# A change to a kernel

A Trainium2 kernel in raw Bass. Each change is traced through the code before it is run; then its result is given, and at the end why.

## The inputs

From the reference program:

~~~python
D_MODEL = 2048
BATCH = 1
SEQ = 256
DEPTH = 1
DEC_BATCH = 8
DEC_SEQ = 4
PAST_LEN = 2048
PAGE_SIZE = 128
N_HEADS = 16
N_KV_HEADS = 4
HEAD_DIM = 64
Q_GROUP = N_HEADS // N_KV_HEADS
ATTN_WIDTH = N_HEADS * HEAD_DIM
KV_WIDTH = N_KV_HEADS * HEAD_DIM
WINDOW = 128
ATTN_BLOCK = 128
ROPE_THETA = 10000.0
POOL_WINDOWS = (2, 4, 8, 16)
N_POOL_GROUPS = 4
POOL_WIDTH = D_MODEL // 2
POOL_GROUP = POOL_WIDTH // N_POOL_GROUPS
POOL_OUT_GROUP = D_MODEL // N_POOL_GROUPS
POOL_HIST = max(POOL_WINDOWS) - 1
IN_WIDTH = ATTN_WIDTH + 2 * KV_WIDTH + POOL_WIDTH + 2 * D_MODEL
PEER_HEADS = 8
N_KEYS = 128
N_EXPERTS = N_KEYS * N_KEYS
D_KEY = 256
HALF_KEY = D_KEY // 2
PEER_TOPK = 16
PEER_CHUNK = 128
ALPHA = (2.0 * DEPTH) ** 0.25
BETA = (8.0 * DEPTH) ** -0.25
LN_EPS = 1e-5
NEG_INF = -1e30
kernel_name = 'hybrid_pool_swa_peer_decode_step'
_drawn_inputs = setup_inputs
def setup_inputs(seed: int = 0) -> dict:
    key = jax.random.key(seed)
    ks = jax.random.split(key, 24)
    f32 = jnp.float32
    buf = min(WINDOW, PAST_LEN)
    nrm = lambda k, shape, scale: jax.random.normal(k, shape, f32) * scale
    return {
        'x_prompt': nrm(ks[0], (BATCH, SEQ, D_MODEL), 1.0),
        'x_sample': nrm(ks[1], (DEC_BATCH, DEC_SEQ, D_MODEL), 1.0),
        'cache_k': nrm(ks[2], (DEC_BATCH, buf, N_KV_HEADS, HEAD_DIM), 1.0),
        'cache_v': nrm(ks[3], (DEC_BATCH, buf, N_KV_HEADS, HEAD_DIM), 1.0),
        'state_pool': nrm(ks[4], (DEC_BATCH, POOL_HIST, POOL_WIDTH), 1.0),
        'w_in': nrm(ks[5], (D_MODEL, IN_WIDTH), D_MODEL ** -0.5),
        'b_in': nrm(ks[6], (IN_WIDTH,), 0.02),
        'attn_sinks': nrm(ks[7], (N_HEADS,), 0.5),
        'w_attn_br': nrm(ks[8], (ATTN_WIDTH, D_MODEL), ATTN_WIDTH ** -0.5),
        'w_pool': nrm(ks[9], (N_POOL_GROUPS, POOL_GROUP, POOL_OUT_GROUP), POOL_GROUP ** -0.5),
        'pool_scale': 1.0 + nrm(ks[10], (N_POOL_GROUPS, POOL_OUT_GROUP), 0.1),
        'w_out': nrm(ks[11], (D_MODEL, D_MODEL), BETA * D_MODEL ** -0.5),
        'ln1_g': 1.0 + nrm(ks[12], (D_MODEL,), 0.02),
        'ln1_b': nrm(ks[13], (D_MODEL,), 0.02),
        'w_query': nrm(ks[14], (D_MODEL, PEER_HEADS * D_KEY), D_MODEL ** -0.5),
        'sub_keys': nrm(ks[15], (PEER_HEADS, 2, N_KEYS, HALF_KEY), HALF_KEY ** -0.5),
        'peer_u': nrm(ks[16], (N_EXPERTS, D_MODEL), D_MODEL ** -0.5),
        'peer_v': nrm(ks[17], (N_EXPERTS, D_MODEL), BETA),
        'ln2_g': 1.0 + nrm(ks[18], (D_MODEL,), 0.02),
        'ln2_b': nrm(ks[19], (D_MODEL,), 0.02),
    }
def setup_inputs(seed=0):
    import zlib
    import numpy as np
    out = dict(_drawn_inputs(seed))
    spreads = {}
    factors = {'b_in': 2.763, 'attn_sinks': 8.0, 'ln2_g': 2.841, 'ln2_b': 2.912}
    for name, (base, spread) in spreads.items():
        noise = np.random.default_rng([zlib.crc32(name.encode()), seed]).standard_normal(out[name].shape)
        drawn = base * np.exp(spread * noise) if base else spread * noise
        out[name] = __import__('jax').numpy.asarray(drawn.astype(out[name].dtype))
    for name, factor in factors.items():
        out[name] = (out[name] * factor).astype(out[name].dtype)
    return out
~~~

## The kernel

This version passes the check below. Parts that the changes do not touch are left out, as marked.

~~~python
from contextlib import ExitStack
import numpy as np
import concourse.bass as bass
from concourse import mybir
F32 = mybir.dt.float32
F32R = mybir.dt.float32r
U32 = mybir.dt.uint32
ALU = mybir.AluOpType
ACT = mybir.ActivationFunctionType
AX_X = mybir.AxisListType.X
P = 128
D = 2048
# ... lines 13 to 15 left out
T = SEQ + NS
# ... lines 17 to 21 left out
PW = D // 2
# ... lines 23 to 27 left out
NEG = -1e30
SCALE = HD ** -0.5
KT = D // P
# ... lines 31 to 37 left out
_u = _o = 0
for _name, (_n, _k) in PHASES.items():
    UNIT0[_name], OUT0[_name] = _u, _o
    _u += _n
    _o += _n * _k
UNITS = _u
BLOCKS = 16
ACT_EV0 = {"u": 0, "kv": 8, "q": 12, "gates": 20, "query": 52, "peer_u": 68}
DVE_EV0 = {"pool": 0, "attn": 16, "out": 32, "peer_v": 48}
# ... lines 47 to 54 stand in the diff
TG = TOKS * 8
H_FIRST = 2
def h_pair(l):
    e = 2 * (l - H_FIRST)
    return range(e, e + 2) if 0 <= e < D // P else ()
FIRST_UNITS = 4
PIECES = 8
W8 = KT * P // PIECES
ROT = (0, 1, 3, 4)
# ... lines 64 to 67 left out
for _name, _n in (("ident", 128), ("cos", T), ("sin", T), ("mask", 2 * WIN), ("smask", WIN + 4 * NS),
# ... lines 69 to 74 left out
for _name, _n in (("b_in", 52), ("scale", 16), ("sink", 16), ("ssink", 4), ("g1", 16), ("b1", 16),
                  ("g2", 16), ("b2", 16)):
# ... lines 77 to 79 left out
def const_table():
# ... lines 81 to 83 left out
    put("ident", np.eye(P))
# ... lines 85 to 91 left out
    put("mask", np.where((j <= WIN + i) & (j > i), 0.0, NEG))
# ... lines 93 to 97 left out
    put("smask", np.concatenate([np.where(j > i, 0.0, NEG),
                                 np.where((new // DS == b) & (new % DS <= i), 0.0, NEG)], 1))
# ... lines 100 to 103 left out
class Tally:
    def __init__(self, sem):
        self.sem, self.base, self.k = sem, 0, 0
    def inc(self, instruction):
        instruction.then_inc(self.sem, 1)
# ... lines 109 to 116 left out
def layer(nc, xT, w_in, w_pool, w_attn, w_out, w_query, keysT, peer_u, peer_v, vecs, consts,
          kcT, vc, stT, k_nat, st_nat,
          yT, kT, vT, uT, us, k_shift, v_shift, st_shift):
    ctx = ExitStack()
    with ctx:
        def sb(name, shape, dt=F32):
            return ctx.enter_context(nc.sbuf_tensor(name, shape, dt))
        def sem(name):
            return ctx.enter_context(nc.semaphore(name))
# ... lines 126 to 130 left out
        R = sb("R", [P, KT, T])
# ... lines 132 to 136 left out
        ones = sb("ones", [P, P])
# ... lines 138 to 160 left out
        GG, o_front = carve(0, 32, T)
# ... lines 162 to 172 left out
        SIN = GG[:, 20:24, :].rearrange("p a t -> p (a t)").rearrange("p (a n) -> p a n", a=8)
        UOUT = GG[:, 30, 0:8 * NS]
        HOUT = GG[:, 31, 0:8 * HIST]
# ... lines 176 to 193 left out
        SQ = GG[:, 26:28, :]
        SUMF, SQF, FIRST, VAR, RS0 = (GG[:, n, :] for n in (22, 23, 24, 25, 28))
# ... lines 196 to 212 left out
        MEAN, o = carve(o, T)
# ... lines 214 to 219 left out
        ps = ctx.enter_context(nc.psum_tensor("ps", [P, 8, 512], F32))
        SB4 = ps[:, 2:6, :]
        SE = ps[:, 2:4, 0:2 * (WIN + NS)]
        TB = ps[:, 6, :]
        OB = ps[:, 7, :]
        SUM, SUMSQ = ps[:, 2, 0:T], ps[:, 5, 0:T]
        LNP = (OB[:, 0:T], ps[:, 2, 0:T])
        TMP, RSTD = ps[:, 5, 0:T], TB[:, 0:T]
# ... lines 228 to 233 stand in the diff
        def C(name):
            return cst[:, CONST[name][0]:CONST[name][1]]
        def V(name):
            return vec[:, VEC[name][0]:VEC[name][1]]
        loaded = [sem(f"half_loaded_{n}") for n in range(4)]
        hi_ready, lo_ready = sem("hi_ready"), sem("lo_ready")
        outs_done = sem("outs_done")
        ev_act, ev_dve = sem("evicted_by_act"), sem("evicted_by_dve")
        x_loaded = [sem(f"x_loaded_{n}") for n in range(8)]
        w_loaded = [[sem(f"first_w_loaded_{q}_{u}") for u in range(FIRST_UNITS)] for q in range(PIECES)]
        w0_hi, w0_lo = sem("first_w_hi"), sem("first_w_lo")
        vec_in = sem("vec_in")
        x_hi, x_lo = sem("x_hi_ready"), sem("x_lo_ready")
        consts_in, keys_cached, values_cached, sinks_in, state_in, keys_in, x_again = (
            sem(n) for n in ("consts_in", "keys_cached", "values_cached", "sinks_in", "state_in", "keys_in", "x_again"))
        d_split, k_rope, q_rope = sem("pooled_split"), sem("k_rotated"), sem("q_rotated")
        q_side = sem("sample_q_side_by_side")
        dve = sem("dve_order")
        v_turned, v_copied = sem("v_turned"), sem("v_copied")
        s_scores = sem("s_scores")
        s_sm, s_exp, s_prob = sem("s_shifted"), sem("s_exp"), sem("s_probs")
        s_pt, s_ptc, s_pv, s_oh, s_ol = (sem(n) for n in (
            "s_probs_turned", "s_probs_copied", "s_pv", "s_o_hi", "s_o_lo"))
        h_q, h_scores, h_sm, h_exp, h_prob = (sem(n) for n in (
            "h_q_staged", "h_scores", "h_shifted", "h_exp", "h_probs"))
        h_pt, h_ptc, h_pv, h_oh, h_ol = (sem(n) for n in (
# ... lines 260 to 267 stand in the diff
        gr_hi, gr_lo, gb_hi, gb_lo = (sem(n) for n in ("gr_hi", "gr_lo", "g_b_hi", "g_b_lo"))
        q_normed = sem("query_normed")
        sc_ev = sem("key_scores_copied")
        r_pe, r_exp_in, r_exp, r_idx = (sem(n) for n in (
            "route_pe", "route_shifted", "route_exp", "route_choices"))
        oh_ready, g_ev, g_stored = sem("onehots_ready"), sem("gates_evicted"), sem("gates_stored")
        a_stored = [sem("gelu_stored_0"), sem("gelu_stored_1")]
        blk_in = [sem("block_in_0"), sem("block_in_1")]
        act_ready, y_init = sem("gated_ready"), sem("y_init")
        stored, u_stored, kv_stored = sem("outputs_stored"), sem("u_stored"), sem("kv_stored")
        ones_set = sem("ones_set")
        u_rows, state_set = sem("u_rows_gathered"), sem("pool_state_set")
# ... lines 280 to 282 left out
        def bc(ap, axis, n):
            a = ap.unsqueeze(axis)
            shape = list(a.shape)
            shape[axis] = n
            return a.broadcast_to(shape)
        def block_piece(sp, b, s, n, i=None):
# ... lines 289 to 294 left out
            if n == 0 and i is not None:
                sp.wait_ge(act_ready, 8 * (2 * i + s + 1))
                for m in range(2):
                    sp.wait_ge(a_stored[m], 16 * (2 * i + s + 3) + 1)
            sp.dma_start(dst, src).then_inc(blk_in[s], 16)
        def gate_bank(j, t):
            return ps[:, 2 + 2 * (j % 2) + t // 2, 256 * (t % 2):256 * (t % 2) + 256].rearrange(
# ... lines 302 to 309 left out
        def tile_shifted(engine, n, e):
            if e < 4:
                engine.wait_ge(shifted, 4 * n + e + 1)
            else:
                engine.wait_ge(ev_dve, NORM_EV0[n] + e + 1)
        def norm_first(ve, own, link, n, take, scale):
            marks, done = {}, NORM_EV0[n]
            def centre(e):
                ve.wait_ge(ev_dve, done + e + 1)
                ve.scalar_tensor_tensor(out=R[:, e, :], in0=TB[:, 0:T], scalar=-float(KT // 2), in1=R[:, e, :],
                                        op0=ALU.mult, op1=ALU.add).then_inc(shifted, 1)
            def centre_ahead(e):
                marks[e] = own.inc(ve.scalar_tensor_tensor(
                    out=R[:, e, :], in0=TB[:, 0:T], scalar=-float(KT // 2) / scale, in1=R[:, e, :],
                    op0=ALU.mult, op1=ALU.add))
            def add_sum(e):
                tile_shifted(ve, n, e)
                if e == 0:
                    marks["sum"] = own.inc(ve.tensor_copy(SUM, R[:, e, :]))
                    return
                ve.wait_ge(dve, marks["sum"])
                if e < KT - 2:
                    marks["sum"] = own.inc(ve.tensor_tensor(SUM, SUM, R[:, e, :], ALU.add))
                else:
                    ve.tensor_tensor(SUMF, SUM, R[:, e, :], ALU.add).then_inc(ln_dve, 1)
            def add_square(e):
                ve.wait_ge(squared, KT * n + e + 1)
                if e == 0:
                    ve.tensor_copy(SUMSQ, SQ[:, 0]).then_inc(sq_added, 1)
                    return
                ve.wait_ge(sq_added, (KT - 2) * n + e)
                if e < KT - 2:
                    ve.tensor_tensor(SUMSQ, SUMSQ, SQ[:, e % 2], ALU.add).then_inc(sq_added, 1)
                else:
                    ve.tensor_tensor(SQF, SUMSQ, SQ[:, e % 2], ALU.add).then_inc(ln_dve, 1)
            def low(e):
                if n == 0:
                    ve.wait_ge(gr_hi, e + 1)
                    ve.scalar_tensor_tensor(out=bl[:, e, 0:T], in0=R[:, e, :], scalar=V("g1")[:, e:e + 1],
                                            in1=bh[:, e, 0:T].bitcast(F32), op0=ALU.mult, op1=ALU.subtract)\
# ... lines 350 to 356 left out
            ve.tensor_tensor(FIRST, R[:, 0, :], R[:, 1, :], ALU.add).then_inc(ln_dve, 1)
            for e in range(2, 4):
                take(e)
            ve.wait_ge(ln_pe, 3 * n + 1)
            for e in range(4):
                centre(e)
            for e in range(4, KT):
                if e > 6:
                    finish(e - 1)
                centre_ahead(e)
                ve.wait_ge(dve, marks[e])
                take(e)
                for f in {4: (0, 1), 5: (2, 3), 6: (4, 5)}.get(e, ()):
                    finish(f)
# ... lines 371 to 376 stand in the diff
                act.wait_ge(sq_added, (KT - 2) * n + e - 1)
            act.activation(SQ[:, e % 2], R[:, e, :], ACT.Square).then_inc(squared, 1)
            if n == 0:
                act.activation(bh[:, e, 0:T], R[:, e, :], ACT.Copy, scale=V("g1")[:, e:e + 1]).then_inc(gr_hi, 1)
        def norm_stats(ve, link):
            ve.wait_ge(ln_pe, 2)
            ve.tensor_copy(MEAN, LNP[0]).then_inc(ln_mean, 1)
            ve.wait_ge(ln_mean, 1)
            link(ve.tensor_tensor(VAR, LNP[0], MEAN, ALU.mult))
            ve.wait_ge(ln_pe, 3)
            ve.scalar_tensor_tensor(out=TMP, in0=LNP[1], scalar=EPS, in1=VAR, op0=ALU.add, op1=ALU.subtract)\
                .then_inc(ln_var, 1)
            ve.wait_ge(ln_sqrt, 1)
            link(ve.reciprocal(RSTD, VAR))
            link(ve.tensor_copy(RS0, RSTD))
            link(ve.tensor_tensor(VAR, RSTD, RS0, ALU.mult))
# ... lines 393 to 412 stand in the diff
            ve.wait_ge(ln_sqrt, 2)
            link(ve.reciprocal(RP, dev))
            link(ve.tensor_tensor(w, RP, var, ALU.mult))
# ... lines 416 to 439 stand in the diff
        def norm_c(pe, n):
            pe.wait_ge(ln_dve, 3 * n + 1)
            pe.matmul(TB[:, 0:T], ones[:, :], FIRST, start=True, stop=True).then_inc(ln_pe, 1)
        def norm_sums(pe):
            pe.wait_ge(ln_dve, 2)
            pe.matmul(LNP[0], ones[:, :], SUMF, start=True, stop=False)
            tile_shifted(pe, 0, KT - 1)
            pe.matmul(LNP[0], ones[:, :], R[:, KT - 1, :], start=False, stop=True).then_inc(ln_pe, 1)
            pe.wait_ge(ln_dve, 3)
            pe.matmul(LNP[1], ones[:, :], SQF, start=True, stop=False)
            pe.wait_ge(squared, KT)
            pe.matmul(LNP[1], ones[:, :], SQ[:, (KT - 1) % 2], start=False, stop=True).then_inc(ln_pe, 1)
        def last_sums(pe):
            def columns(k, a, start):
                for c in range(3):
# ... lines 455 to 473 stand in the diff
                out = HO[c][r, P * (g // 2):P * (g // 2) + P]
                for kb, pr in enumerate(probs):
                    last = pe.matmul(out, VN[:, kb, g * HD:g * HD + HD], pr[:, g, :],
                                     start=(kb == 0), stop=(kb == len(probs) - 1))
            return last
        @block.sync
        def _(sp):
            head_sinks = bc(vecs[0, VEC["sink"][0]:VEC["sink"][1]], 1, DS)
            def load(src, u0, i, j):
                for h in range(2):
                    sp.wait_ge(lo_ready, 2 * (u0 + j) + h - 3 + i * 4)
                    sp.dma_start(raw[:, j % 2, h * HU:h * HU + HU], src[:, h * HU:h * HU + HU])\
                        .then_inc(loaded[2 * (j % 2) + h], 16)
            def stream(src, u0, n, first=0):
                with sp.Fori(0, n // 2) as i:
                    for j in range(2):
                        load(src[first + 2 * i + j], u0, i, j)
            for q in range(PIECES):
                x, s = slice(2 * q, 2 * q + 2), slice(W8 * q, W8 * q + W8)
                sp.dma_start(R[:, x, :], xT[:, x, :]).then_inc(x_loaded[q], 16)
                for u in range(FIRST_UNITS):
                    sp.dma_start(first_w(u, raw, RAW2)[:, s], w_in[u, :, s]).then_inc(w_loaded[q][u], 16)
            sp.dma_start(vec[:, :], vecs).then_inc(vec_in, 16)
            for u in (4, 5):
                for h in range(2):
                    sp.wait_ge(w0_lo, FIRST_UNITS * (4 * h + 3) + u - 3)
                    sp.dma_start(raw[:, u % 2, h * HU:h * HU + HU], w_in[u, :, h * HU:h * HU + HU])\
                        .then_inc(loaded[2 * (u % 2) + h], 16)
            sp.dma_start(cst[:, :], consts).then_inc(consts_in, 16)
            sp.dma_start(SIN, stT).then_inc(state_in, 16)
            stream(w_in, 6, 18, first=6)
            sp.wait_ge(d_split, PG)
            sp.wait_ge(u_stored, 32)
            sp.wait_ge(q_rope, 2)
            sp.dma_start(KC[:, :, :, 0:WIN], kcT).then_inc(keys_cached, 16)
            sp.dma_start(VC, vc).then_inc(values_cached, 16)
            for odd in range(2):
                sp.dma_start(SS[64 * odd:64 * odd + 64, 0:1], head_sinks, allow_slow_non_contiguous=True)\
                    .then_inc(sinks_in, 16)
            stream(w_in, 24, 28, first=24)
# ... lines 514 to 516 left out
            sp.wait_ge(h_pv, 2 * QG)
            sp.wait_ge(kv_stored, 32)
            sp.dma_start(R[:, :, :], xT).then_inc(x_again, 16)
            stream(w_out, UNIT0["out"], 8)
            sp.wait_ge(ev_dve, DVE_EV0["attn"] + KT)
            sp.dma_start(SK, keysT).then_inc(keys_in, 16)
            stream(w_out, UNIT0["out"] + 8, 8, first=8)
            stream(w_query, UNIT0["query"], 16)
            stream(peer_u, UNIT0["peer_u"], (BLOCKS - 1) * 8)
            sp.wait_ge(g_stored, 64 * WITH + 65)
            for n in range(2):
                sp.wait_ge(a_stored[n], 33)
            for j in range(8):
                load(peer_u[(BLOCKS - 1) * 8 + j], UNIT0["peer_u"] + (BLOCKS - 1) * 8, 0, j)
                block_piece(sp, j // 4, j // 4, j % 4)
            with sp.Fori(0, BLOCKS // 2 - 1) as i:
                for s in range(2):
                    for j in range(8):
                        load(peer_v[16 * i + 8 * s + j], UNIT0["peer_v"] + 8 * s, 8 * i, j)
# ... lines 536 to 548 stand in the diff
                pool.wait_ge(hi_ready, mark)
                s = slice(h * HU, h * HU + HU)
                pool.tensor_tensor(wl[:, j, s], raw[:, j, s], wh[:, j, s].bitcast(F32),
                                   ALU.subtract).then_inc(lo_ready, 1)
            def lower(i, j):
                for h in range(2):
                    lower_half(j, h, 4 * i + 2 * j + h + 1)
            pool.wait_ge(w0_lo, FIRST_UNITS * PIECES)
            pool.sem_inc(lo_ready, 2 * FIRST_UNITS)
# ... lines 558 to 562 left out
        def _(act):
            def hi(phase, i, j):
# ... lines 565 to 567 left out
                for h in range(2):
                    act.wait_ge(loaded[2 * k + h], 16 * ((UNIT0[phase] - FIRST_UNITS) // 2 + (j + 1) // 2 + 1) + i * 8)
                    s = slice(h * HU, h * HU + HU)
                    act.activation(wh[:, k, s], raw[:, k, s], ACT.Copy).then_inc(hi_ready, 1)
            def wait_out(phase, n):
                act.wait_ge(outs_done, OUT0[phase] + n + 2)
            def units(phase, n, first, body, step=2):
                with act.Fori(0, n // step) as i:
                    for j in range(step):
                        hi(phase, first + step * i, j)
                        body(first + step * i, j)
# ... lines 579 to 581 left out
            for q in range(PIECES):
                x, s = slice(2 * q, 2 * q + 2), slice(W8 * q, W8 * q + W8)
                act.wait_ge(x_loaded[q], 16)
                act.activation(ah[:, x, :], R[:, x, :], ACT.Copy).then_inc(x_hi, 1)
                for u in range(FIRST_UNITS):
                    act.wait_ge(w_loaded[q][u], 16)
                    act.activation(first_w(u, wh, WH2)[:, s], first_w(u, raw, RAW2)[:, s], ACT.Copy)\
# ... lines 589 to 592 left out
            def ev_u(i, j, bank=None):
                bank = j if bank is None else bank
                wait_out("u", i + j)
                bias = V("b_in")[:, bass.ds(i + j, 1)]
                act.activation(UP[:, bass.ds(i + j, 1), 16:16 + SEQ], ps[:, bank:bank + 1, 0:SEQ], ACT.Identity,
                               bias=bias)
                act.activation(US[:, bass.ds(i + j, 1), :, 16:20].rearrange("p a b s -> p (a b) s"),
                               ps[:, bank, SEQ:T].rearrange("p (b s) -> p b s", b=DB),
                               ACT.Identity, bias=bias).then_inc(ev_act, 1)
            act.wait_ge(outs_done, 2)
            for h in range(2):
                act.wait_ge(loaded[h], 16)
                s = slice(h * HU, h * HU + HU)
                act.activation(wh[:, 0, s], raw[:, 0, s], ACT.Copy).then_inc(hi_ready, 1)
# ... lines 607 to 609 left out
            act.activation(bh[:, :, T:T + 1], V("g1").unsqueeze(2), ACT.Copy).then_inc(gb_hi, 1)
            act.activation(bh[:, :, T + 1:T + 2], V("b1").unsqueeze(2), ACT.Copy).then_inc(gb_hi, 1)
            act.wait_ge(ev_act, 8)
            act.activation(HOUT.rearrange("p (a s) -> p a s", a=8), UP[:, :, 16 + SEQ - HIST:], ACT.Copy)\
                .then_inc(u_rows, 1)
            act.activation(UOUT.rearrange("p (a s) -> p a s", a=8 * DB),
                           US[:, :, :, 16:20].rearrange("p a b s -> p (a b) s"), ACT.Copy).then_inc(u_rows, 1)
            act.wait_ge(x_lo, 8)
            def ev_kv(i, j):
                wait_out("kv", i + j)
                act.activation(R[:, bass.ds(8 + i + j, 1), :], ps[:, j:j + 1, 0:T], ACT.Identity,
                               bias=V("b_in")[:, bass.ds(8 + i + j, 1)]).then_inc(ev_act, 1)
            def ev_q(i, j):
                wait_out("q", i + j)
                act.activation(R[:, bass.ds(i + j, 1), :], ps[:, j:j + 1, 0:T], ACT.Identity,
                               bias=V("b_in")[:, bass.ds(12 + i + j, 1)]).then_inc(ev_act, 1)
            def ev_gate(i, j):
                wait_out("gates", i + j)
                act.activation(GG[:, bass.ds(i + j, 1), :], ps[:, j % 2:j % 2 + 1, 0:T], ACT.Sigmoid,
                               bias=V("b_in")[:, bass.ds(20 + i + j, 1)]).then_inc(ev_act, 1)
# ... lines 630 to 638 left out
            for j in range(SAMPLE_UNITS):
                if j == 0:
                    act.wait_ge(v_turned, 1)
                    act.wait_ge(d_split, PG)
                    act.activation(VN, TB.rearrange("p (a b) -> p a b", a=2), ACT.Copy).then_inc(v_copied, 1)
                    act.activation(VS[0:NS, :], OB[0:NS, 0:KW], ACT.Copy).then_inc(v_copied, 1)
# ... lines 645 to 648 left out
                if j == 5:
                    act.wait_ge(s_pt, 1)
                    act.activation(CS, TB.rearrange("p (a b) -> p a b", a=4), ACT.Copy).then_inc(s_ptc, 1)
                    act.activation(SM[0:NS].rearrange("p a b -> p (a b)")[:, 0:4 * P],
                                   ps[0:NS, 2, :], ACT.Copy).then_inc(s_ptc, 1)
                hi("gates", 0, j)
                if j == 7:
                    act.wait_ge(s_pv, 1)
                    for odd in range(2):
                        act.activation(own_rows(bh, odd), own_cols(odd), ACT.Copy).then_inc(s_oh, 1)
                ev_gate(0, j)
            def attn_out(m, c):
                act.wait_ge(h_pv, 2 * m + c + 1)
                act.activation(o_tiles(bh, m, c), HO[c].rearrange("p (a b) -> p a b", a=2), ACT.Copy)\
                    .then_inc(h_oh, 1)
            with act.Fori(0, QG) as m:
                first = SAMPLE_UNITS + HEAD_UNITS * m
                for j in range(HEAD_UNITS):
# ... lines 667 to 673 left out
                    if j in (3, 4, 5):
# ... lines 675 to 677 left out
                        act.activation(dst, TB.rearrange("p (a b) -> p a b", a=4), ACT.Copy).then_inc(h_ptc, 1)
                    hi("gates", first, j)
                    if j == 5:
                        attn_out(m, 0)
                    ev_gate(first, j)
                attn_out(m, 1)
            act.dma_start(k_shift, k_nat[:, DS:, :]).then_inc(stored, 16)
            act.dma_start(v_shift, vc[DS:, :, :]).then_inc(stored, 16)
            act.dma_start(st_shift, st_nat[:, DS:, :]).then_inc(stored, 16)
# ... lines 687 to 696 left out
            def ev_query(l):
# ... lines 698 to 700 left out
                for e in h_pair(l):
                    g, b = V("g1")[:, e:e + 1], V("b1")[:, e:e + 1]
                    act.wait_ge(n_aff, e + 1)
                    act.activation(ah[:, e, :], R[:, e, :], ACT.Identity, scale=g, bias=b).then_inc(n_hi, 1)
                    act.wait_ge(n_hi, e + 1)
                    act.activation(R[:, e, :], R[:, e, :], ACT.Identity, scale=g, bias=b).then_inc(n_full, 1)
# ... lines 707 to 710 left out
            def ev_peer(i, j):
# ... lines 712 to 714 left out
                act.activation(ST[:, j // 4, j % 4, :], ps[:, j % 2, 0:T], ACT.Gelu).then_inc(ev_act, 1)
# ... lines 716 to 746 left out
            with act.Fori(0, 60) as i:
                for j in range(2):
                    hi("peer_v", 2 * i, j)
            for u in range(8):
                if u < 7:
                    hi("peer_v", 120 + u - u % 2, u % 2)
                for e in {2: range(5)}.get(u, (2 * u - 1, 2 * u) if u > 2 else ()):
                    norm_tile(act, 1, e)
# ... lines 755 to 768 stand in the diff
            def link(instruction):
                ve.wait_ge(dve, own.inc(instruction))
            for s in (h_prob, h_ol, g_ev):
                ve.sem_inc(s, 1)
            ve.memset(tiny[:, :], 0.0)
            ve.memset(ones[:, :], 1.0 / D).then_inc(ones_set, 1)
            ve.wait_ge(ones_set, 1)
            for q in range(PIECES):
                x, s = slice(2 * q, 2 * q + 2), slice(W8 * q, W8 * q + W8)
                ve.wait_ge(x_hi, q + 1)
                ve.tensor_tensor(al[:, x, :], R[:, x, :], ah[:, x, :].bitcast(F32), ALU.subtract).then_inc(x_lo, 1)
                for u in range(FIRST_UNITS):
                    ve.wait_ge(w0_hi, FIRST_UNITS * q + u + 1)
                    ve.tensor_tensor(first_w(u, wl, WL2)[:, s], first_w(u, raw, RAW2)[:, s],
                                     first_w(u, wh, WH2)[:, s].bitcast(F32), ALU.subtract).then_inc(w0_lo, 1)
# ... lines 784 to 788 left out
            for n, name in enumerate(("g1", "b1")):
                ve.wait_ge(gb_hi, n + 1)
                ve.tensor_tensor(bl[:, :, T + n:T + n + 1], V(name).unsqueeze(2),
                                 bh[:, :, T + n:T + n + 1].bitcast(F32), ALU.subtract).then_inc(gb_lo, 1)
# ... lines 793 to 795 left out
            for g in range(PG):
                t = slice(2 * g, 2 * g + 2)
                src = (UP[:, t], US[:, t])
                for level in range(g + 1):
# ... lines 800 to 802 left out
                    ve.tensor_tensor(dst[0][:, :, lo:], src[0][:, :, lo:], src[0][:, :, lo - step:-step], ALU.add)
                    link(ve.tensor_tensor(dst[1][:, :, :, lo:], src[1][:, :, :, lo:],
                                          src[1][:, :, :, lo - step:-step], ALU.add))
                    src = dst
                link(ve.tensor_tensor(src[0][:, :, 16:32], src[0][:, :, 16:32], bc(ratio[:, g, :], 1, 2), ALU.mult))
                w = 1.0 / (2 << g)
                ve.scalar_tensor_tensor(out=PD[:, :, 0:SEQ], in0=src[0][:, :, 16:], scalar=w,
                                        in1=UP[:, t, 16:], op0=ALU.mult, op1=ALU.subtract)
                for k in range(2):
                    last = ve.scalar_tensor_tensor(
                        out=PD[:, k, SEQ:T].rearrange("p (b s) -> p b s", b=DB), in0=src[1][:, k, :, 16:],
                        scalar=w, in1=US[:, 2 * g + k, :, 16:], op0=ALU.mult, op1=ALU.subtract)
                link(last)
                link(ve.tensor_copy(bh[:, t, 0:T], PD))
                ve.tensor_tensor(bl[:, t, 0:T], PD, bh[:, t, 0:T].bitcast(F32), ALU.subtract).then_inc(d_split, 1)
                ve.wait_ge(d_split, g + 1)
            angles = ps[:, 4, 0:T], ps[:, 5, 0:T]
            for bank, name in zip(angles, ("cos", "sin")):
                link(ve.tensor_copy(bank, C(name)))
            def rope(a, b, t0, t1, n, done):
                cos, sin = (bc(t, 1, n) for t in angles)
                ve.tensor_tensor(t0, b, sin, ALU.mult)
                link(ve.tensor_tensor(t1, a, sin, ALU.mult))
                ve.tensor_tensor(a, a, cos, ALU.mult)
                link(ve.tensor_tensor(b, b, cos, ALU.mult))
                ve.tensor_tensor(a, a, t0, ALU.subtract)
                last = ve.tensor_tensor(b, b, t1, ALU.add)
# ... lines 830 to 838 left out
            def softmax(buf, n, sink, x, shifted):
                link(ve.tensor_reduce(SX[:, 0, x], buf[:, :, 0:n], AX_X, ALU.max))
                link(ve.tensor_tensor(SX[:, 0, x], SX[:, 0, x], sink, ALU.max))
                ve.tensor_tensor(SX[:, 1, x], sink, SX[:, 0, x], ALU.subtract).then_inc(shifted, 1)
                ve.tensor_tensor(buf[:, :, 0:n], buf[:, :, 0:n], bc(SX[:, 0, x], 2, n), ALU.subtract)\
                    .then_inc(shifted, 1)
            def divide(buf, n, x, exped, value, done):
                ve.wait_ge(exped, value)
                link(ve.tensor_reduce(SX[:, 2, x], buf[:, :, 0:n], AX_X, ALU.add))
                link(ve.tensor_tensor(SX[:, 2, x], SX[:, 2, x], SX[:, 1, x], ALU.add))
                link(ve.reciprocal(SX[:, 3, x], SX[:, 2, x]))
                ve.tensor_tensor(buf[:, :, 0:n], buf[:, :, 0:n], bc(SX[:, 3, x], 2, n), ALU.mult)\
# ... lines 851 to 859 left out
            for half in range(2):
                last = ve.tensor_copy(KC[:, half, :, WIN:], bc(K2[:, half, SEQ:T], 1, DB))
# ... lines 862 to 875 left out
            for a in range(2):
                ve.scalar_tensor_tensor(out=SM[:, 2 * a:2 * a + 2, 0:WIN], in0=cached[:, a, :, 0:WIN], scalar=SCALE,
                                        in1=bc(mask[:, 0:WIN], 1, 2), op0=ALU.mult, op1=ALU.add)
# ... lines 879 to 897 left out
            with ve.Fori(0, QG) as m:
# ... lines 899 to 911 left out
                for c in range(2):
                    ve.wait_ge(h_oh, 2 * m + c + 1)
                    ve.tensor_tensor(o_tiles(bl, m, c), HO[c].rearrange("p (a b) -> p a b", a=2),
                                     o_tiles(bh, m, c).bitcast(F32), ALU.subtract).then_inc(h_ol, 1)
                own.stop(QG)
            for o in range(16):
                ve.wait_ge(outs_done, OUT0["pool"] + o + 2)
                ve.scalar_tensor_tensor(out=GG[:, o, :], in0=ps[:, ROT[o % 4], 0:T], scalar=V("scale")[:, o:o + 1],
                                        in1=GG[:, o, :], op0=ALU.mult, op1=ALU.mult).then_inc(ev_dve, 1)
            ve.wait_ge(ev_dve, 16)
            with ve.Fori(0, 4) as i:
                own.start(i, 4 * 3)
                for j in range(4):
# ... lines 925 to 930 left out
                    ve.tensor_tensor(al[:, bass.ds(o, 1), :], m, ah[:, bass.ds(o, 1), :].bitcast(F32),
                                     ALU.subtract).then_inc(ev_dve, 1)
                own.stop(4)
            ve.wait_ge(x_again, 16)
            def take_out(e):
                ve.wait_ge(outs_done, OUT0["out"] + e + 2)
                ve.scalar_tensor_tensor(out=R[:, e, :], in0=R[:, e, :], scalar=ALPHA, in1=ps[:, e % 2, 0:T],
                                        op0=ALU.mult, op1=ALU.add).then_inc(ev_dve, 1)
# ... lines 939 to 946 left out
            def ev_query(l):
# ... lines 948 to 954 left out
                ve.tensor_tensor(QT[:, l % 2, :], QT[:, l % 2, :], RSTD, ALU.mult).then_inc(q_normed, 1)
            def h_tile(e):
                link(ve.tensor_tensor(R[:, e, :], R[:, e, :], LNP[0], ALU.subtract))
                ve.tensor_tensor(R[:, e, :], R[:, e, :], RSTD, ALU.mult).then_inc(n_aff, 1)
            def h_low(e):
                ve.wait_ge(n_full, e + 2)
                ve.tensor_tensor(al[:, e:e + 2, :], R[:, e:e + 2, :], ah[:, e:e + 2, :].bitcast(F32),
                                 ALU.subtract).then_inc(n_lo, 1)
# ... lines 963 to 973 left out
            ve.tensor_scalar(R[:, :, :], R[:, :, :], ALPHA, None, ALU.mult).then_inc(y_init, 1)
# ... lines 975 to 995 left out
            for h in range(0, PH, 2):
                for n in range(2):
                    a, b = (TV[:, :, 2 * (h + n) + half, :] for half in range(2))
                    for c in range(CH):
                        mark = own.inc(ve.tensor_tensor(LS[:, n, c, :].rearrange("p (a b) -> p a b", a=16),
                                                        bc(a[:, c], 2, 16), bc(b[:, c], 1, 16), ALU.add))
# ... lines 1002 to 1006 left out
            ve.tensor_tensor(flat(CV), flat(CV), flat(CS1).broadcast_to([TC, CH * PH, TOPK]), ALU.subtract)\
# ... lines 1008 to 1016 left out
            for c in range(CH):
                for half, (x, out) in enumerate(((X1, I1), (X2, I2))):
                    e4 = picked.rearrange("p (h k) j -> p h k j", h=PH)
                    ks = bc(bc(iota16, 1, PH), 2, TOPK)
                    link(ve.tensor_tensor(e4, bc(x[:, c], 3, 16), ks, ALU.is_equal))
                    names = TI[:, c].rearrange("p (h s) j -> p s h j", s=2)[:, half]
                    link(ve.tensor_tensor(e4, e4, bc(names, 2, TOPK), ALU.mult))
                    link(ve.tensor_reduce(out[:, c].rearrange("p h k -> p (h k)"), picked, AX_X, ALU.add))
            ve.wait_ge(r_exp, 1)
            link(ve.tensor_reduce(flat(CS1).rearrange("p a b -> p (a b)"), flat(CV), AX_X, ALU.add))
            link(ve.reciprocal(CS1, CS1))
            ve.tensor_tensor(flat(GA), flat(CV), flat(CS1).broadcast_to([TC, CH * PH, TOPK]), ALU.mult)\
                .then_inc(r_idx, 1)
            for n, dst in enumerate((I1T, I2T, gT[:, :])):
                ve.wait_ge(r_pe, NHALF + n + 1)
                link(ve.tensor_copy(dst, ps[:, 4 + n, 0:T]))
            link(ve.tensor_copy(gh[:, :], gT[:, :]))
            link(ve.tensor_tensor(gl[:, :], gT[:, :], gh[:, :].bitcast(F32), ALU.subtract))
            e1, marks = ps[:, 6, :].rearrange("p (t e) -> p t e", t=TOKS), {}
            iotas = ps[:, 7, :].rearrange("p (t e) -> p t e", t=TOKS)
            link(ve.tensor_copy(iotas, bc(C("iota"), 1, TOKS)))
# ... lines 1038 to 1043 left out
            def one_hots(i, j):
                ve.tensor_tensor(OH[:, j % 2, 0], iotas, spread(I2T, i, j), ALU.is_equal)
                ve.wait_ge(dve, marks["e1"])
                for half, g in enumerate((gh, gl)):
                    last = ve.tensor_tensor(OH[:, j % 2, 1 + half], e1, spread(g, i, j).bitcast(F32), ALU.mult)
                last.then_inc(oh_ready, 1)
            def gate_step(i, j, ahead):
                n = 8 * i + j
                ve.wait_ge(r_pe, NHALF + 3 + n + 1)
                both = ps[:, 2 + 2 * (j % 2):4 + 2 * (j % 2), :].rearrange("p b (t s e) -> p (b t) s e", t=2, s=2)
# ... lines 1054 to 1061 left out
                ve.tensor_tensor(to[:, :, :, TOKS * j:TOKS * j + TOKS].rearrange("p a e t -> p t (a e)"),
                                 both[:, :, 0, :], GS, ALU.add).then_inc(g_ev, 1)
# ... lines 1064 to 1075 left out
            def gate(s, e):
                a = AB[:, s, e, :].rearrange("p (w t) -> p w t", w=WITH)
                g = GB[:, s].rearrange("p w (e t) -> p w e t", e=8)[:, :, e, :]
                link(ve.tensor_tensor(a, a, g, ALU.mult))
                link(ve.tensor_copy(bh[:, 8 * s + e, 0:T], AB[:, s, e, :]))
                ve.tensor_tensor(bl[:, 8 * s + e, 0:T], AB[:, s, e, :], bh[:, 8 * s + e, 0:T].bitcast(F32),
                                 ALU.subtract).then_inc(act_ready, 1)
            def take(o, j, i):
                ve.wait_ge(outs_done, OUT0["peer_v"] + i + o + 2)
                ve.tensor_tensor(R[:, j, :], R[:, j, :], ps[:, ROT[(o + 2) % 4], 0:T], ALU.add).then_inc(ev_dve, 1)
# ... lines 1086 to 1098 left out
                        take(16 * s + 2 * u + j, 2 * u + j, 32 * i)
            with ve.Fori(0, BLOCKS // 2 - 1) as i:
                own.start(i, 32)
                for s in range(2):
                    v_block(i, s)
                own.stop(BLOCKS // 2 - 1)
            v_block(BLOCKS // 2 - 1, 0)
            def take_last(e):
                ve.wait_ge(outs_done, OUT0["peer_v"] + 16 * (BLOCKS - 1) + e + 2)
# ... lines 1108 to 1113 stand in the diff
        def _(pe):
            def product(bank, slot, tiles, mh, ml, u, m_wait=None, cols=T):
                out = ps[:, bank, 0:cols]
                for first in range(0, len(tiles), 8):
                    half = list(enumerate(tiles))[first:first + 8]
                    for n, (t, k) in half:
                        w = wh[:, slot, t * P:t * P + P]
                        if t % 8 == 0:
                            pe.wait_ge(hi_ready, 2 * u + t // 8 + 1)
# ... lines 1123 to 1126 left out
                    for n, (t, k) in half:
                        if t % 8 == 0:
                            pe.wait_ge(lo_ready, 2 * u + t // 8 + 1)
                        last = pe.matmul(out, wl[:, slot, t * P:t * P + P], mh(k), start=False,
                                         stop=(n == len(tiles) - 1))
# ... lines 1132 to 1138 left out
            def units(phase, n, first, evicted, ev0, t, step=2):
                with pe.Fori(0, n // step) as i:
                    for j in range(step):
                        unit(phase, evicted, ev0, first + step * i, j, a_op(t[0]), a_op(t[1]))
# ... lines 1143 to 1146 left out
            for _ in range(7):
                pe.matmul(OB[:, 0:P], ones[:, :], ones[:, :], start=True, stop=True)
            def first_products(q, u, m, ready):
                pe.wait_ge(ready, q + 1)
                pe.wait_ge(w0_hi, FIRST_UNITS * q + u + 1)
                for k in (2 * q, 2 * q + 1):
                    pe.matmul(ps[:, u, 0:T], first_w(u, wh, WH2)[:, k * P:k * P + P], m[:, k, :],
                              start=(k == 0 and m is ah), stop=False)
            def first_low(q, u):
                pe.wait_ge(w0_lo, FIRST_UNITS * q + u + 1)
                for k in (2 * q, 2 * q + 1):
                    last = pe.matmul(ps[:, u, 0:T], first_w(u, wl, WL2)[:, k * P:k * P + P], ah[:, k, :],
# ... lines 1159 to 1177 left out
            def gate_unit(first, j):
                unit("gates", ev_act, ACT_EV0["gates"], first, j, a_op(ah), a_op(al))
            pe.wait_ge(ev_act, 12)
            pe.wait_ge(consts_in, 16)
            for c in range(2):
                for v in range(2):
                    pe.transpose(TB[:, (2 * c + v) * P:(2 * c + v + 1) * P], V2[:, v, c * P:c * P + P], ident)
            for v in range(2):
                last = pe.transpose(OB[0:NS, v * P:v * P + P], V2[:, v, SEQ:T], ident)
            last.then_inc(v_turned, 1)
            for j in range(SAMPLE_UNITS):
                if j == 3:
                    pe.wait_ge(q_side, 1)
                    pe.wait_ge(keys_cached, 16)
                    for p in range(DB // 2):
                        for half in range(2):
                            for odd in range(2):
                                b, n = 2 * p + odd, WIN + NS
                                last = pe.matmul(ps[64 * odd:64 * odd + 64, 2 + p // 2, n * (p % 2):n * (p % 2) + n],
# ... lines 1197 to 1199 left out
                if j == 5:
                    pe.wait_ge(s_prob, 1)
                    for g in range(KVH):
                        pe.transpose(TB[:, g * P:g * P + P], SM[:, g, 0:WIN], ident)
                    for g in range(KVH):
                        last = pe.transpose(ps[0:NS, 2, g * P:g * P + P], SM[:, g, WIN:WIN + NS], ident)
# ... lines 1206 to 1229 left out
            with pe.Fori(0, QG) as m:
                first = SAMPLE_UNITS + HEAD_UNITS * m
# ... lines 1232 to 1390 left out
def kernel(x_prompt, x_sample, cache_k, cache_v, state_pool, w_in, b_in, attn_sinks, w_attn_br,
# ... lines 1392 to 1413 left out
        np.repeat(attn_sinks.reshape(KVH, QG).T, NS, axis=0),
        ln1_g.reshape(KT, P).T, ln1_b.reshape(KT, P).T, ln2_g.reshape(KT, P).T, ln2_b.reshape(KT, P).T], axis=1)
# ... lines 1416 to 1440 left out
    yT, kT, vT, uT, us, k_shift, v_shift, st_shift = (got[f"out_{k}"] for k in outs)
# ... lines 1442 to 1452 left out
~~~

## The check

Each version is built for the chip and then run in the instruction-level simulator with its race detector on. The run must end, and the outputs must be finite and agree with the reference within bounds. A version can fail by a data race, a semaphore race, a deadlock, NaN or inf, wrong values, a read of memory that it has not written, or a refusal by the build. The simulator fills memory that was never written with NaN and refuses most reads of bytes that still belong to an earlier tile. The race detector takes semaphore waits and drains, with what follows from them, as order. Queue order serves between TensorE's matmuls and transposes, except in the row-tile case below; on another engine it does not order a compute instruction's write after an earlier compute instruction's read, whatever the distance. It also counts as data races, when nothing orders them, two engines on one PSUM bank and 32-partition quadrant, reads included; two matmuls from different row tiles of one tiling mode into one bank and quadrant; and two Pool instructions in which different Q7 cores both read or both write the same 16 partitions, the cores being counted from each operand's start partition. A wait on an engine's compute instruction covers its earlier compute instructions. Most reads of SBUF or PSUM bytes last written under another tensor's name are refused, padding included.

## Change 1, to the kernel above

~~~diff
--- before.py
+++ after.py
@@ -47,8 +47,10 @@
 NORM_EV0 = DVE_EV0["out"], DVE_EV0["peer_v"] + 16 * (BLOCKS - 1)
 SAMPLE_UNITS = 8
 HEAD_UNITS = (32 - SAMPLE_UNITS) // QG
-POOL_PAIRS = range(2, 8)
-AFFINE = 13
+CENTRE_POOL = (range(3, 5), range(6, 8), range(9, 11), range(13, 14))
+CENTRE_PE = (5, 8, 11, 12, 14, 15)
+CENTRE_DVE = (0, 1, 2)
+BY_ACT, BY_POOL, BY_DVE = (0, *range(2, 8), 9, 11, 13), (1, 8, 10, 12, 14), (15,)
 TOK3 = T // 3
 BEFORE, WITH = 5, 9
 TOKS = T // (WITH * 8)
@@ -228,6 +230,8 @@
         STAT = ps[0:TOK3, 3, 0:3], ps[0:TOK3, 4, 0:3]
         S3 = GG[0:TOK3, 29, 128:146].rearrange("p (n c) -> p n c", c=3)
         RP, RP1 = ps[0:TOK3, 4, 3:6], ps[0:TOK3, 4, 6:9]
+        SUMA, NEG = GG[:, 21, :], GG[:, 31, 0:P]
+        CEN = [ps[:, b, 0:T] for b in (0, 1, 2, 5, 3, 4)]
         ONE, DIAG = GG[0:TOK3, 29, 0:P], GG[0:TOK3, 30, :].rearrange("p (c t) -> p c t", c=3)
         HO = (OB[:, 0:256], OB[:, 256:512])
         ident = cst[:, CONST["ident"][0]:CONST["ident"][1]]
@@ -260,8 +264,9 @@
             "h_probs_turned", "h_probs_copied", "h_pv", "h_o_hi", "h_o_lo"))
         ln_pe, ln_dve, n_aff, n_hi, n_lo = (sem(n) for n in (
             "ln_pe", "ln_dve", "ln_scaled", "h_hi", "h_lo"))
-        n_full, y_affine = sem("h_ready"), sem("y_affine_by_dve")
-        ln_mean, ln_pcentred = sem("ln_mean"), sem("ln_centred_by_pool")
+        n_full, y_affine, y_pool = sem("h_ready"), sem("y_affine_by_dve"), sem("y_affine_by_pool")
+        ln_mean, ln_pcentred, ln_tcentred = sem("ln_mean"), sem("ln_centred_by_pool"), sem("ln_centred_by_pe")
+        sum_full, rstd_copied = sem("last_sum_full"), sem("rstd_copied")
         ln_centred, ln_var, ln_sqrt, y_normed = (sem(n) for n in (
             "ln_centred", "ln_variance", "ln_sqrt", "y_normed"))
         shifted, squared, sq_added = sem("r_shifted"), sem("r_squared"), sem("square_added")
@@ -371,6 +376,10 @@
                 for f in {4: (0, 1), 5: (2, 3), 6: (4, 5)}.get(e, (e - 1,)):
                     low(f)
             low(KT - 1)
+            if n == 1:
+                ve.wait_ge(ln_dve, 3 + 3)
+                tile_shifted(ve, 1, KT - 1)
+                ve.tensor_tensor(SUMA, SUMF, R[:, KT - 1, :], ALU.add).then_inc(sum_full, 1)
         def norm_tile(act, n, e):
             tile_shifted(act, n, e)
             if e >= 2:
@@ -393,20 +402,14 @@
             link(ve.scalar_tensor_tensor(out=VAR, in0=TMP, scalar=-0.5, in1=VAR, op0=ALU.mult, op1=ALU.mult))
             link(ve.scalar_tensor_tensor(out=RSTD, in0=VAR, scalar=1.5, in1=RSTD, op0=ALU.add, op1=ALU.mult))
         def norm_last(ve, link):
-            by_pool = [2 * p + j for p in POOL_PAIRS for j in range(2)]
-            own_tiles = [e for e in range(KT) if e not in by_pool]
             def affine(e):
                 ve.wait_ge(n_aff, KT + e + 1)
                 ve.tensor_scalar(R[:, e, :], R[:, e, :], V("g2")[:, e:e + 1], V("b2")[:, e:e + 1],
                                  ALU.mult, ALU.add).then_inc(y_affine, 1)
-            def centre(e):
-                ve.tensor_tensor(R[:, e, :], R[:, e, :], LNP[0], ALU.subtract).then_inc(ln_centred, 1)
             mean, var, dev, w = (S3[:, n] for n in range(4))
             ve.wait_ge(ln_pe, 3 + 2)
             link(ve.tensor_copy(mean, STAT[0]))
             link(ve.tensor_tensor(w, STAT[0], mean, ALU.mult))
-            ve.wait_ge(ln_mean, 2)
-            centre(own_tiles[0])
             ve.wait_ge(ln_pe, 3 + 3)
             ve.scalar_tensor_tensor(out=var, in0=STAT[1], scalar=EPS, in1=w, op0=ALU.add, op1=ALU.subtract)\
                 .then_inc(ln_var, 1)
@@ -416,24 +419,36 @@
             link(ve.scalar_tensor_tensor(out=w, in0=RP, scalar=-0.5, in1=w, op0=ALU.mult, op1=ALU.mult))
             link(ve.scalar_tensor_tensor(out=RP1, in0=w, scalar=1.5, in1=RP, op0=ALU.add, op1=ALU.mult))
             ve.tensor_tensor(DIAG, bc(ident[0:TOK3, 0:TOK3], 1, 3), bc(RP1, 2, TOK3), ALU.mult).then_inc(ln_dve, 1)
-            for e in own_tiles[1:]:
-                centre(e)
-            ve.wait_ge(ln_pe, 3 + 4)
+            ve.wait_ge(ln_mean, 2)
+            for e in CENTRE_DVE:
+                ve.tensor_tensor(R[:, e, :], R[:, e, :], LNP[0], ALU.subtract).then_inc(ln_centred, 1)
+            ve.wait_ge(ln_pe, 3 + 5)
             for e in range(KT):
-                if e in by_pool:
-                    ve.wait_ge(ln_pcentred, by_pool.index(e) // 2 + 1)
+                if e in CENTRE_PE:
+                    ve.wait_ge(ln_tcentred, CENTRE_PE.index(e) + 1)
+                    ve.wait_ge(rstd_copied, 1)
+                    ve.tensor_tensor(R[:, e, :], CEN[CENTRE_PE.index(e)], RS0, ALU.mult).then_inc(n_aff, 1)
+                    continue
+                if e in CENTRE_DVE:
+                    ve.wait_ge(ln_centred, CENTRE_DVE.index(e) + 1)
                 else:
-                    ve.wait_ge(ln_centred, own_tiles.index(e) + 1)
+                    ve.wait_ge(ln_pcentred, sum(1 for tiles in CENTRE_POOL if tiles[0] <= e))
                 ve.tensor_tensor(R[:, e, :], R[:, e, :], RSTD, ALU.mult).then_inc(n_aff, 1)
-                if e - 2 >= AFFINE:
-                    affine(e - 2)
-            for e in range(KT - 2, KT):
+            for e in BY_DVE:
                 affine(e)
         def norm_pool(pool):
             pool.wait_ge(ln_mean, 2)
-            for p in POOL_PAIRS:
-                r = R[:, 2 * p:2 * p + 2, :]
-                pool.tensor_tensor(r, r, bc(MEAN, 1, 2), ALU.subtract).then_inc(ln_pcentred, 1)
+            def affine(e):
+                pool.wait_ge(n_aff, KT + e + 1)
+                pool.tensor_scalar(R[:, e, :], R[:, e, :], V("g2")[:, e:e + 1], V("b2")[:, e:e + 1],
+                                   ALU.mult, ALU.add).then_inc(y_pool, 1)
+            for n, tiles in enumerate(CENTRE_POOL):
+                r = R[:, tiles[0]:tiles[-1] + 1, :]
+                pool.tensor_tensor(r, r, bc(MEAN, 1, len(tiles)), ALU.subtract).then_inc(ln_pcentred, 1)
+                if n == 1:
+                    affine(BY_POOL[0])
+            for e in BY_POOL[1:]:
+                affine(e)
         def norm_act(act):
             act.wait_ge(ln_var, 1)
             act.activation(VAR, TMP, ACT.Sqrt).then_inc(ln_sqrt, 1)
@@ -455,19 +470,25 @@
                     last = pe.matmul(STAT[k][:, c:c + 1], a[:, c * TOK3:c * TOK3 + TOK3],
                                      ones[:, 0:1], start=(start and c == 0), stop=(not start and c == 2))
                 return last
-            sums = SUMF, SQF
-            last = R[:, KT - 1, :], SQ[:, (KT - 1) % 2]
+            def centre(n):
+                pe.matmul(CEN[n], ident, R[:, CENTRE_PE[n], :], start=True, stop=False)
+                pe.matmul(CEN[n], NEG, SUMA, start=False, stop=True).then_inc(ln_tcentred, 1)
             pe.wait_ge(ln_dve, 3 + 3)
-            pe.matmul(LNP[0], ones[:, :], SUMF, start=True, stop=False)
-            for k in range(2):
-                columns(k, sums[k], True)
+            columns(0, SUMF, True)
+            columns(1, SQF, True)
             tile_shifted(pe, 1, KT - 1)
-            pe.matmul(LNP[0], ones[:, :], last[0], start=False, stop=True)
-            columns(0, last[0], False).then_inc(ln_pe, 1)
+            columns(0, R[:, KT - 1, :], False).then_inc(ln_pe, 1)
             pe.wait_ge(squared, 2 * KT)
-            columns(1, last[1], False).then_inc(ln_pe, 1)
+            columns(1, SQ[:, (KT - 1) % 2], False).then_inc(ln_pe, 1)
+            pe.wait_ge(sum_full, 1)
+            pe.matmul(LNP[0], ones[:, :], SUMA, start=True, stop=True).then_inc(ln_pe, 1)
+            centre(0)
             pe.wait_ge(ln_dve, 3 + 4)
             pe.matmul(RSTD, ONE, DIAG.rearrange("p c t -> p (c t)"), start=True, stop=True).then_inc(ln_pe, 1)
+            pe.wait_ge(ln_centred, len(CENTRE_DVE))
+            pe.matmul(LNP[0], ONE, DIAG.rearrange("p c t -> p (c t)"), start=True, stop=True).then_inc(ln_pe, 1)
+            for n in range(1, len(CENTRE_PE)):
+                centre(n)
         def values(pe, c, probs):
             for g in range(KVH):
                 r = slice(64 * (g % 2), 64 * (g % 2) + 64)
@@ -536,13 +557,21 @@
                         if j < 4:
                             block_piece(sp, 2 * i + s + 2, s, j, i)
             stream(peer_v, UNIT0["peer_v"] + 112, 16, first=112)
-            for e in range(0, KT, 2):
-                if e < AFFINE:
-                    sp.wait_ge(y_normed, min(e + 2, AFFINE))
-                if e + 2 > AFFINE:
-                    sp.wait_ge(y_affine, e + 2 - AFFINE)
-                sp.dma_start(yT[:, e:e + 2, :], R[:, e:e + 2, :]).then_inc(stored, 16)
-            sp.wait_ge(stored, 16 * (3 + KT // 2))
+            def store(first, end):
+                for e in range(first, end):
+                    if e in BY_ACT:
+                        sp.wait_ge(y_normed, BY_ACT.index(e) + 1)
+                    elif e in BY_POOL:
+                        sp.wait_ge(y_pool, BY_POOL.index(e) + 1)
+                    else:
+                        sp.wait_ge(y_affine, BY_DVE.index(e) + 1)
+                sp.dma_start(yT[:, first:end, :], R[:, first:end, :]).then_inc(stored, 16)
+            for e in range(2):
+                store(e, e + 1)
+            for e in range(2, KT - 2, 2):
+                store(e, e + 2)
+            store(KT - 1, KT)
+            sp.wait_ge(stored, 16 * (3 + 2 + 6 + 2))
         @block.gpsimd
         def _(pool):
             def lower_half(j, h, mark):
@@ -755,14 +784,19 @@
                 if u == 6:
                     act.activation(tiny[:, 1:2], tiny[:, 0:1], ACT.Sqrt)
             norm_tile(act, 1, KT - 1)
-            act.wait_ge(ln_pe, 3 + 2)
-            act.activation(MEAN, LNP[0], ACT.Copy).then_inc(ln_mean, 1)
             act.wait_ge(ln_var, 2)
             act.activation(S3[:, 2], S3[:, 1], ACT.Sqrt).then_inc(ln_sqrt, 1)
-            for e in range(AFFINE):
+            act.wait_ge(ln_pe, 3 + 4)
+            act.activation(MEAN, LNP[0], ACT.Copy).then_inc(ln_mean, 1)
+            for e in BY_ACT:
                 act.wait_ge(n_aff, KT + e + 1)
                 act.activation(R[:, e, :], R[:, e, :], ACT.Identity, scale=V("g2")[:, e:e + 1],
                                bias=V("b2")[:, e:e + 1]).then_inc(y_normed, 1)
+                if e == 0:
+                    act.wait_ge(ln_pe, 3 + 6)
+                    act.activation(RS0, LNP[0], ACT.Copy).then_inc(rstd_copied, 1)
+            act.wait_ge(y_pool, len(BY_POOL))
+            act.dma_start(yT[:, KT - 2, :], R[:, KT - 2, :]).then_inc(stored, 16)
         @block.vector
         def _(ve):
             own = Tally(dve)
@@ -1108,6 +1142,7 @@
                 ve.tensor_tensor(R[:, e, :], R[:, e, :], ps[:, ROT[(e + 2) % 4], 0:T], ALU.add).then_inc(ev_dve, 1)
             ve.wait_ge(act_ready, 8 * BLOCKS)
             link(ve.memset(ONE, 1.0))
+            link(ve.memset(NEG, -1.0 / D))
             norm_first(ve, own, link, 1, take_last, 1.0)
             norm_last(ve, link)
         @block.tensor
~~~

### Trace

1. Hunks, in order.
 - Constants: `CENTRE_POOL`, `CENTRE_PE` and `CENTRE_DVE` divide the centring; `BY_ACT`, `BY_POOL` and `BY_DVE` divide the affine step.
 - Views: `SUMA` = GG tile 21, `NEG` = GG tile 31 columns 0:128, `CEN` = banks 0,1,2,5,3,4.
 - Semaphores: `y_pool`, `ln_tcentred`, `sum_full`, `rstd_copied`.
 - `norm_first`: for n == 1, DVE writes `SUMA`.
 - `norm_last`: centre and scale are reorganised, with PE tiles read from `CEN`.
 - `norm_pool`: four centring groups, with the first affine after group n=1 and the other affines last.
 - `last_sums`: new PE order, `centre(n)`, and a second use of `LNP[0]` (bank 7).
 - Sync: stores split up. ACT: MEAN after the sqrt, a copy to `RS0`, and a store of tile 14. DVE: memset of `NEG`.

2. Coverage. Centring: pool 3,4,6,7,9,10,13; PE 5,8,11,12,14,15; DVE 0,1,2. That is 16 tiles, each once. Affine: ACT 0,2,3,4,5,6,7,9,11,13; pool 1,8,10,12,14; DVE 15. That is also 16, each once.

3. Does the local name `NEG` break the constant `NEG = -1e30`? The printed uses of the constant are `put("mask", ...)` and `put("smask", ...)`, both in `const_table`, outside `layer`. Inside `layer` the printed uses are the new matmul and memset, both after the assignment. Nothing printed in `layer` wants the float.

4. `ln_pe` values. Norm 0 leaves 3 and `norm_c` for n = 1 gives 4. Then `columns(0, R15)` gives 5, `columns(1, SQ)` 6, the `SUMA` matmul 7, RSTD 8, and the second `LNP[0]` product 9. The waits are 3+2 for STAT[0], 3+3 for STAT[1], 3+4 for MEAN on ACT, 3+5 before `RSTD` is read, and 3+6 before the `RS0` copy. All match. `ln_dve`: FIRST 4, SUMF and SQF 6, DIAG 7; PE waits 6 and 7.

5. `SUMA`. DVE waits `ln_dve` 6, both increments its own, which come from `add_sum(14)` and `add_square(14)`. The latter needs `squared` 31, from ACT's tile 14, and ACT does not wait for `sum_full` before that. Then `tile_shifted(ve, 1, 15)` covers R15. `SUMF + R15` is the full column sum. PE waits `sum_full` 1 before its first read, so the read is of finished data.

6. `NEG`. `link(ve.memset(NEG, -1.0 / D))` precedes `norm_first`; PE's `sum_full` wait covers it. HOUT's copy used the same tile early, but the printed `GG[:, bass.ds(i + j, 1), :]` gate eviction later overwrites all 32 tiles. The carves that may overlay these bytes in the peer phase are left out. The memset sits beside the `ONE` memset after `act_ready` 8*BLOCKS, and nothing printed puts another live value there. Numerically NEG.T @ SUMA is minus the mean in every row, and ident @ R adds the tile, so `CEN` holds R minus mean.

7. Bank 0, `centre(0)`. `take_last(14)` reads ROT[0] = 0 and `take_last(15)` reads ROT[1] = 1. Both come before `sum_full` on DVE, and R15 is complete by the wait in step 5. Bank 0 is free when PE starts it. Its two matmuls are start then accumulate, with no other group open in that bank.

8. Banks 3 and 4. `columns` starts after `ln_dve` 6, after `take_last(12)` and `(13)` read 3 and 4. DVE's reads of STAT and its RP, RP1 writes in bank 4 all precede DIAG, whose increment makes `ln_dve` 7. `centre(4)` and `centre(5)` in banks 3 and 4 come after PE waits 7. DVE reads STAT[0] in bank 3 while PE may write bank 4: different banks. Bank 2 (SUM) and bank 5 (SUMSQ) had their last reads in SUMF and SQF, before that.

9. Bank 7, the sharpest reuse. PE writes the mean; ACT waits 7 and copies it to MEAN, making `ln_mean` 2. DVE waits `ln_mean` 2, then reads `LNP[0]` for tiles 0,1,2, making `ln_centred` 3. PE waits `ln_centred` 3 before writing the replicated reciprocal deviation. That wait covers DVE's reads and, through DVE's own wait, ACT's read. ACT then waits 9 and copies to RS0 while PE is in banks 1,2,5,3,4 and DVE in bank 6. The PSUM rule about two engines in one bank and quadrant is respected.

10. Bank 6: `norm_c` wrote TB and the centring reads on DVE precede `ln_dve` 7, so PE's RSTD write follows. It is not rewritten after. The `CEN` reads wait `ln_tcentred` 1..6 in the order 5,8,11,12,14,15, and each has its own bank, so PE writing the next tile does not touch the bank DVE reads.

11. Could a cycle arise? DVE: STAT, var (`ln_var` 2), then ACT sqrt, DIAG, `ln_mean` 2. ACT after the sqrt needs `ln_pe` 7, which needs only `sum_full`, given earlier by DVE. PE does `centre(0)`, needs `ln_dve` 7, then `ln_centred` 3; DVE supplies both without `ln_pe` 8. DVE e=5 needs `rstd_copied`; ACT gives it after tile 0's affine, which needs `n_aff` 17, made by e=0. Pool's `affine(1)` sits after group n=1 and needs `n_aff` 18; DVE e=1 does not wait on pool. e=9 waits group 3, which pool reaches after that. No cycle.

12. Pool counts: e=3,4 wait 1; 6,7 wait 2; 9,10 wait 3; 13 waits 4. These match the group starts 3,6,9,13. `n_aff` begins at 16 and the loop runs e = 0..15 in order, so KT+e+1 is exact.

13. Are old reads of R ordered against the centring writes? ACT's Square reads precede its MEAN copy on ACT; DVE and pool wait `ln_mean` 2. PE's reads of R5, R8 and so on precede their `ln_tcentred`. PE's read of R15 in `columns` is earlier still on PE. Pool's R10 write is followed by `ln_pcentred`, DVE's product, `n_aff`, then pool's affine: ordered.

14. Operand legality. `CEN * RS0`, `R * RSTD` and `R - LNP[0]` each take one PSUM input, within the Trainium skill's PSUM page limit for VectorE. Pool touches only R, MEAN and the g2, b2 columns, all SBUF. ACT reads PSUM into SBUF fp32. The matmul operands are 128x128 by 128x288 and 96x128 by 96x288, inside a bank. `vec` for pool: the left-out lines hide the first `vec_in` waits, but printed DVE reads of V precede `n_aff`, which pool waits on.

15. Stores. Sync: tiles 0, 1, six pairs 2..13, and 15, nine DMAs; ACT: tile 14 after `y_pool` 5. With the three shift stores that is 13, and the wait is 16*(3+2+6+2) = 208. Pair (8,9): tile 8 waits `y_pool` 2, tile 9 waits `y_normed` 8, which are their indices plus one. Only the grand total is waited on, so partial counts cannot mislead.

16. Weighing. The riskiest access is PE's second write of bank 7, closed by `pe.wait_ge(ln_centred, len(CENTRE_DVE))` together with DVE's `ln_mean` wait. The residue is the hidden carve overlay for GG tiles 21 and 31. No fault is found in printed lines; the forecast is that the version should pass.

Verdict before the run: it passes the check (chance of passing: 85 in 100).

### Result

The version passed the check. It also gave the right result on a Trainium2 chip.

## Why change 1 passed

A near version failed with a data race:

~~~text
PsumBankConflict: PSUM bank conflict (core 0): DVE READ(ps) and the earlier Activation READ(ps) both use PSUM bank 7, partitions 0-31, and nothing orders them: the earlier instruction is Activation instruction #1144 and engine DVE is only synchronized with Activation instructions through #1143.
Prior Instruction I-2608 : ACT Activation wait:S[ln_pe]>=7 out=[dt.float32@F_set+13272:[[15879, 128], [1, 288]]] in=[dt.float32@ps_set+3584:[[4096, 128], [1, 288]], 0, 1, 0] func=ActivationFunctionType.Copy  update:S[ln_mean]++1
[cut]
~~~

From that version to this one (the hunks that bear on the fault; 2 others are left out):

~~~diff
--- before.py
+++ after.py
@@ -420,5 +420,5 @@
             link(ve.scalar_tensor_tensor(out=RP1, in0=w, scalar=1.5, in1=RP, op0=ALU.add, op1=ALU.mult))
             ve.tensor_tensor(DIAG, bc(ident[0:TOK3, 0:TOK3], 1, 3), bc(RP1, 2, TOK3), ALU.mult).then_inc(ln_dve, 1)
-            ve.wait_ge(ln_pe, 3 + 4)
+            ve.wait_ge(ln_mean, 2)
             for e in CENTRE_DVE:
                 ve.tensor_tensor(R[:, e, :], R[:, e, :], LNP[0], ALU.subtract).then_inc(ln_centred, 1)
@@ -482,4 +486,6 @@
             pe.wait_ge(ln_dve, 3 + 4)
             pe.matmul(RSTD, ONE, DIAG.rearrange("p c t -> p (c t)"), start=True, stop=True).then_inc(ln_pe, 1)
+            pe.wait_ge(ln_centred, len(CENTRE_DVE))
+            pe.matmul(LNP[0], ONE, DIAG.rearrange("p c t -> p (c t)"), start=True, stop=True).then_inc(ln_pe, 1)
             for n in range(1, len(CENTRE_PE)):
                 centre(n)
@@ -783,10 +789,11 @@
             act.wait_ge(ln_pe, 3 + 4)
             act.activation(MEAN, LNP[0], ACT.Copy).then_inc(ln_mean, 1)
-            act.wait_ge(ln_pe, 3 + 5)
-            act.activation(RS0, RSTD, ACT.Copy).then_inc(rstd_copied, 1)
             for e in BY_ACT:
                 act.wait_ge(n_aff, KT + e + 1)
                 act.activation(R[:, e, :], R[:, e, :], ACT.Identity, scale=V("g2")[:, e:e + 1],
                                bias=V("b2")[:, e:e + 1]).then_inc(y_normed, 1)
+                if e == 0:
+                    act.wait_ge(ln_pe, 3 + 6)
+                    act.activation(RS0, LNP[0], ACT.Copy).then_inc(rstd_copied, 1)
             act.wait_ge(y_pool, len(BY_POOL))
             act.dma_start(yT[:, KT - 2, :], R[:, KT - 2, :]).then_inc(stored, 16)
~~~

The weakest place is bank 7. ACT copies `LNP[0]` into MEAN, and DVE reads the same `LNP[0]` to centre tiles 0, 1 and 2. Two reads still conflict: the checker counts two engines in one bank and 32-partition quadrant, and the Trainium skill's PSUM page reports the error for ScalarE reads against VectorE reads.

`ve.wait_ge(ln_mean, 2)` keeps them apart, since ACT's copy makes that increment. The near version had `ve.wait_ge(ln_pe, 3 + 4)` there. ACT's copy waits for the same 7, so PE released both engines together. The message names exactly that copy (`wait:S[ln_pe]>=7`, offset 3584 = 7*512, `ln_mean`) as the prior read, and says DVE is synchronized only through #1143, the instruction before it (likely the Sqrt). The DVE reader is not printed; it is likely the first `CENTRE_DVE` subtraction.

The near version also let ACT copy `RSTD` in bank 6 after `ln_pe` 8, which releases DVE's `RSTD` products too. No message shows that pair. Here PE puts a second product in bank 7, behind `pe.wait_ge(ln_centred, len(CENTRE_DVE))`, and ACT's `RS0` copy reads that, so DVE has bank 6 to itself. The near version on a chip: not run.

The trace in hindsight. The forecast was right. Step 9 decided it: "DVE waits `ln_mean` 2, then reads `LNP[0]`" is the ordering the near version lacked, and the same step separates ACT's `RS0` copy in bank 7 from DVE in bank 6.

Step 11 is false in "needs ln_pe 7, which needs only `sum_full`": before that matmul PE also passes `ln_dve` 6, `tile_shifted` and `squared` 2*16 = 32. ACT gives 32 in `norm_tile(act, 1, KT - 1)`, ahead of its Sqrt, so no cycle follows.

Steps 3, 6 and 14 rested partly on left-out lines: uses of `NEG`, the carve overlay of GG tiles 21 and 31, and the first `vec_in` waits. The pass shows no fault from them in the run.

To carry over. When a change lets ScalarE and VectorE both read one PSUM bank and 32-partition quadrant after a matmul, check that one engine waits on the other's increment, directly or through another engine's waits, because waiting on the same matmul count orders neither read. Check likewise that a second matmul into that bank waits for both readers.
